# A change to a kernel

A Trainium2 kernel in raw Bass. Each change is traced through the code before it is run; then its result is given, and at the end why.

## The inputs

From the reference program:

~~~python
D_MODEL = 1024
BATCH = 1
SEQ = 128
DEPTH = 2
DEC_BATCH = 1
DEC_SEQ = 256
PAST_LEN = 128
GRID_W = 64
N_EVEN = (DEPTH + 1) // 2
N_ODD = DEPTH // 2
EPS = 1e-6
GLA_HEADS = 4
GLA_DK = D_MODEL // 16
GLA_DV = D_MODEL // 8
GLA_RANK = 16
GLA_CHUNK = 64
GLA_GATE_TAU = 16.0
GMLP_GROUPS = 4
GMLP_DIM = D_MODEL // 8
GMLP_CHUNK = 128
ATT_HEADS = 8
ATT_KV_HEADS = 2
HEAD_DIM = D_MODEL // ATT_HEADS
Q_BLOCK = 128
ROPE_THETA = 10000.0
MOE_GROUPS = 4
MOE_PER_GROUP = 8
N_EXPERTS = MOE_GROUPS * MOE_PER_GROUP
MOE_TOPK = 2
D_EXPERT = D_MODEL // 4
GLA_QK_W = GLA_HEADS * GLA_DK
GLA_V_W = GLA_HEADS * GLA_DV
GMLP_W = GMLP_GROUPS * GMLP_DIM
EVEN_SPLITS = (GLA_QK_W, 2 * GLA_QK_W, 2 * GLA_QK_W + GLA_V_W, 2 * GLA_QK_W + 2 * GLA_V_W,
               2 * GLA_QK_W + 2 * GLA_V_W + GLA_RANK, 2 * GLA_QK_W + 2 * GLA_V_W + 2 * GLA_RANK,
               2 * GLA_QK_W + 2 * GLA_V_W + 2 * GLA_RANK + GMLP_W)
EVEN_MIX = GLA_V_W + GMLP_W
ATT_Q_W = ATT_HEADS * HEAD_DIM
~~~

The reference program's inputs, by name, type and shape:

~~~text
x_prompt: float32 [1, 128, 1024]
x_sample: float32 [1, 256, 1024]
state_gla: float32 [1, 1, 2, 4, 64, 128]
cache_k: float32 [1, 1, 128, 2, 128]
cache_v: float32 [1, 1, 128, 2, 128]
c: float32 [1, 1024]
c_ctx: float32 [1024]
w_mod: float32 [2, 1024, 6144]
b_mod: float32 [2, 6144]
norm1_g: float32 [2, 1024]
norm2_g: float32 [2, 1024]
w_in_even: float32 [1, 1024, 2592]
w_gate_up: float32 [1, 2, 16, 256]
b_gate_up: float32 [1, 2, 256]
gla_norm_g: float32 [1, 128]
w_spatial: float32 [1, 4, 128, 128]
b_spatial: float32 [1, 4, 128]
w_out_even: float32 [1, 1024, 1024]
w_in_odd: float32 [1, 1024, 1536]
q_norm_g: float32 [1, 128]
k_norm_g: float32 [1, 128]
w_out_odd: float32 [1, 1024, 1024]
w_router_group: float32 [2, 1024, 4]
b_router_group: float32 [2, 4]
w_router_expert: float32 [2, 1024, 32]
b_router_expert: float32 [2, 32]
w_exp_gate: float32 [2, 32, 1024, 256]
w_exp_up: float32 [2, 32, 1024, 256]
w_exp_down: float32 [2, 32, 256, 1024]
final_norm_g: float32 [1024]
~~~

## The kernel

This version passes the check below. Parts that the changes do not touch are left out, as marked.

~~~python
from contextlib import ExitStack
import numpy as np
import concourse.bass as bass
from concourse import mybir
P = 128
D = 1024
KC = D // P
NB = 3
T = NB * P
EPS = 1e-6
COLS = 512
RING = 6
# ... lines 13 to 18 left out
N_EXP, PER_GROUP, MOE_GROUPS = 32, 8, 4
F_EXP = D // 4
PAIRS = N_EXP // 2
# ... lines 22 to 25 left out
PLACES = MAX_ROUNDS * PAIRS + 4
# ... lines 27 to 35 left out
def shape_constants():
# ... lines 37 to 56 left out
    return {
        "k_ident": np.eye(P, dtype=np.float32),
        "k_before": (i[:, None] < i[None, :]).astype(np.float32),
        "k_iota": np.broadcast_to(i.astype(np.float32), (P, P)).copy(),
# ... lines 61 to 63 left out
        "k_dest": np.broadcast_to(1.0 + i[:, None, None] + (T * np.arange(2))[None, :, None] + (P * np.arange(NB))[None, None, :],
# ... lines 65 to 105 left out
FIRST, SECOND = weight_chunks()
# ... lines 107 to 120 left out
def build(nc, d, outs):
    ctx = ExitStack()
    sems = {}
    def S(name):
        if name not in sems:
            sems[name] = ctx.enter_context(nc.semaphore(name))
        return sems[name]
    address = {}
    def sb(name, cols, dt=F32, parts=P):
        address[name] = (nc.sbuf_base + 31) // 32 * 32
        return ctx.enter_context(nc.sbuf_tensor(name, [parts, cols], dt))
    with ctx:
        ring = sb("ring", RING * 4096)
        x_t = sb("x", NB * D)
        h_t = sb("h", NB * D)
        ht_t = sb("ht", KC * T)
        gs_t = sb("shift_scale", 4 * D)
        gt_t = sb("gate_rows", 2 * D)
        ar = sb("arena", 11264)
        ident = sb("ident", P)
        before = sb("before", P)
# ... lines 142 to 150 left out
        mod_rows = nc.dram_tensor("mod_rows", (2, 6, 2, D), F32, kind="Internal").ap()
        h_rows = [nc.dram_tensor(f"h_rows_{l}", (T, D), F32, kind="Internal").ap() for l in range(2)]
        X = x_t[:, :].rearrange("p (b n) -> p b n", b=NB)
        H = h_t[:, :].rearrange("p (b n) -> p b n", b=NB)
        HT = ht_t[:, :].rearrange("p (b k t) -> p b k t", b=NB, k=KC)
        GS = gs_t[:, :].rearrange("p (a s n) -> p a s n", a=2, s=2)
        GT = gt_t[:, :].rearrange("p (s n) -> p s n", s=2)
# ... lines 158 to 161 left out
        def bank(b):
            return psum[:, b, :]
        def rounded(name, base, col, cols):
            t = nc.alloc_sbuf_tensor_at(name, [P, cols], F32R, offset=address[base] + 4 * col)
            return t[:, :]
        class View:
            def __init__(self, base):
                self.at, self.base = 0, base
            def __call__(self, cols, pattern=None, parts=P, **sizes):
                v = self.base[0:parts, self.at:self.at + cols]
                self.at += cols
# ... lines 173 to 180 left out
        q_ms, q_rs, q_rt = ([sm(12), sm(12), sm(6)] for _ in range(3))
# ... lines 182 to 184 left out
        mod_part = [vm(COLS) for _ in range(2)]
        bias_rows = vm(P, parts=24)
        bias_cols = vm(24)
        col_tmp, col_gain, col_shift = (vm(16, "p (k s) -> p k s", k=KC) for _ in range(3))
# ... lines 189 to 237 left out
        OT = HT
        vx = View(ar)
        XT = vx(KC * P, "p (k s) -> p k s", k=KC)
        XS = [vx(D) for _ in range(2)]
        Y_HI = rounded("y_top", "arena", vx.at, D)
        in_slot = vx(D)[:, 0:6 * P].rearrange("p (i s) -> p i s", i=6)
        SGM = [vx(256) for _ in range(2)]
        HID = [vx(256) for _ in range(2)]
        HTS = [vx(256, "p (k s) -> p k s", k=2) for _ in range(2)]
# ... lines 247 to 249 left out
        Y_LO = rounded("y_low", "arena", vx.at, D)
        vx(D)
# ... lines 252 to 261 left out
        oh = [vx(NB * 32, "p (b n) -> p b n", b=NB) for _ in range(2)]
# ... lines 263 to 274 left out
        from_row = [vx(1) for _ in range(2)]
        token = [vx(2) for _ in range(2)]
        ACC = ht_t[:, :].rearrange("p (b n) -> p b n", b=NB)
        UPD_M = [XT.rearrange("p k s -> p (k s)")[:, n * 512:(n + 1) * 512] for n in range(2)]
# ... lines 279 to 315 left out
        def _(sp):
# ... lines 317 to 324 left out
            sp.dma_start(ident[:, :], d["k_ident"]).then_inc(S("front_small"), 16)
            sp.dma_start(pick[:, :], d["k_pick"]).then_inc(S("front_small"), 16)
            sp.dma_start(bias_rows[0:16, :], d["b_mod"][0, 0:2 * D].rearrange("(r c) -> r c", c=P)).then_inc(S("front_small"), 16)
# ... lines 328 to 338 left out
            def experts(l, before_first):
# ... lines 340 to 343 left out
                R = rounds_of(sp, l)
                with sp.Fori(1, R * (PAIRS // 2)) as i:
                    for u in range(2):
                        first_expert = sp.snap(((i * 2 + u) % PAIRS) * 2)
# ... lines 348 to 356 left out
                return R
            R = experts(0, lambda slot: used_up(sp, last_in(slot, len(FIRST))))
            sp.wait_ge(S("moe0_gate_up"), R * PAIRS - 1)
            for j in range(2):
                load_chunk(len(FIRST) + j)
            sp.wait_ge(S("moe0_down"), R * (2 * PAIRS) - 2)
            load_chunk(len(FIRST) + 2)
            sp.wait_ge(S("moe0_gate_up"), R * PAIRS)
            for j in range(3, 5):
                load_chunk(len(FIRST) + j)
            sp.wait_ge(S("moe0_down"), R * (2 * PAIRS))
# ... lines 368 to 373 left out
        def _(pool):
            def load(dst, src, sem):
                pool.dma_start(dst, src).then_inc(S(sem), 16)
            def load_rows(u, part, dst, sem):
# ... lines 378 to 380 left out
                pool.dma_start(dst, src.rearrange("(o n) -> o n", o=1).broadcast_to([P, n])).then_inc(S(sem), 16)
            with nc.allow_non_contiguous_dma(reason="small vectors by channel"):
                load(WA, d["w_in_even"][0].rearrange("(k p) n -> p k n", k=KC)[:, :, A_COL:A_COL + 2 * GLA_RANK], "decay_small")
                load(b_gate, d["b_gate_up"][0].rearrange("a (c p) -> p (a c)", p=P), "decay_small")
            pool.memset(WGU, 0.0).then_inc(S("pool_steps"), 1)
            pool.wait_ge(S("pool_steps"), 1)
            for j in range(4):
                for a in range(2):
                    rows = slice(32 * j + a * GLA_RANK, 32 * j + (a + 1) * GLA_RANK)
                    load(WGU[rows, a * QK_W:(a + 1) * QK_W], d["w_gate_up"][0, a], "decay_small")
            pool.wait_ge(S("mod_part_ps"), 3)
            load(WS_RAW, d["w_spatial"][0].rearrange("g t s -> t g s"), "even_first")
            load(MASKS_F32, d["k_masks"].rearrange("p l t -> p (l t)"), "even_first")
            load(before[:, :], d["k_before"], "state_in")
            load(iota[:, :], d["k_iota"], "state_in")
            load(dest, d["k_dest"], "state_in")
# ... lines 397 to 399 left out
            for a in range(2):
                for h in range(GLA_HEADS):
                    r = 64 * (h % 2)
                    load(S0[r:r + 64, a, h, :], d["state_gla"][0, 0, a, h], "state_in")
            load(GLAG, d["gla_norm_g"][0].rearrange("(o n) -> o n", o=1).broadcast_to([P, P]), "state_in")
            def load_router(l):
                with nc.allow_non_contiguous_dma(reason="router weights"):
                    load(WR[:, :, 0:4], d["w_router_group"][l].rearrange("(k p) n -> p k n", k=KC), "router_in")
                    load(WR[:, :, 4:36], d["w_router_expert"][l].rearrange("(k p) n -> p k n", k=KC), "router_in")
                    load(BR[:, 0:4], d["b_router_group"][l].rearrange("(o n) -> o n", o=1), "router_in")
                    load(BR[:, 4:36], d["b_router_expert"][l].rearrange("(o n) -> o n", o=1), "router_in")
# ... lines 411 to 415 left out
            load(spatial_bias, d["b_spatial"][0].rearrange("(o g) t -> o (g t)", o=1), "decay_small")
            def store_rest(group):
                for i in mods(group):
                    pool.wait_ge(S("rest_row_ready"), i - FRONT + 1)
                    _, rows, gains = rest_buffers(i)
# ... lines 421 to 429 left out
            pool.tensor_tensor(sg_all, sg_all, GLAG.rearrange("p (o v) -> p o v", o=1).broadcast_to([P, 12, P]), ALU.mult).then_inc(S("gla_gain_ready"), 1)
# ... lines 431 to 441 left out
            load_rows(1, (0, 2), gs_t[:, :], "rows_in")
            load_router(0)
            def experts(l):
                u = 2 * l + 1
                def M(name):
                    return S(f"moe{l}_{name}")
# ... lines 448 to 476 left out
                    gather(q, q, static=True)
                if l == 0:
                    store_rest("places")
                load_rows(u, (2, 3), gt_t[:, :], "gate_in")
                if l == 0:
                    load_rows(2, (0, 2), gs_t[:, :], "rows_in")
                pool.wait_ge(S("table_ready"), 2 * l + 2)
                R = rounds_of(pool, l)
                with pool.Fori(0, R * (PAIRS // 2)) as i:
                    for v in range(2):
                        pair(i * 2 + v, v)
# ... lines 488 to 493 stand in the diff
            load(CK, d["cache_k"][0, 0].rearrange("t g n -> t (g n)"), "odd_small")
            load(CV, d["cache_v"][0, 0].rearrange("t g n -> t (g n)"), "odd_small")
            load(ROPE, d["k_rope"], "odd_small")
            load(GQ, d["q_norm_g"][0].rearrange("(o n) -> o n", o=1).broadcast_to([P, P]), "odd_small")
            load(GK, d["k_norm_g"][0].rearrange("(o n) -> o n", o=1).broadcast_to([P, P]), "odd_small")
            store_rest("attention")
            load_rows(2, (2, 3), gt_t[:, :], "gate_in")
            pool.wait_ge(S("qk_normed"), 3)
            pool.wait_ge(S("qkv_ready"), 12)
            pool.dma_start(outs["new_cache_k"][0, 0].rearrange("t g n -> t (g n)"), QKV[:, 0, 1024:1280]).then_inc(S("stored"), 16)
            pool.dma_start(outs["new_cache_v"][0, 0].rearrange("t g n -> t (g n)"), QKV[:, 0, 1280:1536]).then_inc(S("stored"), 16)
            pool.wait_ge(S("probs_t_used"), 6)
            load_rows(3, (0, 2), gs_t[:, :], "rows_in")
# ... lines 507 to 513 stand in the diff
                pool.dma_start(dst, H[:, b, :]).then_inc(S("stored"), 16)
            pool.wait_ge(S("stored"), 16 * 9)
        @block.tensor
        def _(pe):
            def chunk(name, n):
                j = CHUNKS.index((name, n))
                pe.wait_ge(S(f"chunk_in_{slot_of(j)}"), 16 * fills_of(j))
                return RC[:, slot_of(j)]
            def turn(b, first_bank, ready, count):
                pe.wait_ge(S(ready), count)
                for half in range(2):
                    for kk in range(4):
                        t = pe.transpose(psum[:, first_bank + half, kk * P:(kk + 1) * P], H[:, b, 4 * half + kk:D:KC], ident[:, :])
                    t.then_inc(S("turned"), 1)
            def turn_flat(b):
                pe.wait_ge(S("h_ready"), 2 * b + 2)
                for half in range(2):
                    for kk in range(4):
                        k = 4 * half + kk
                        t = pe.transpose(psum[:, 2 * b + half, kk * P:(kk + 1) * P], H[:, b, k * P:(k + 1) * P], ident[:, :])
                    t.then_inc(S("turned"), 1)
            def turn_for_router(u, b):
                if b > 0:
                    transposed(u, b - 1)
                for half in range(2):
                    pe.wait_ge(S("h_ready"), 2 * NB * u + 2 * b + half + 1)
                    for kk in range(4):
                        k = 4 * half + kk
                        t = pe.transpose(psum[:, ROUTER_TURN_BANK[u] + half, kk * P:(kk + 1) * P], H[:, b, k * P:(k + 1) * P], ident[:, :])
# ... lines 543 to 546 left out
            def project(to, b, w, cols=COLS):
                for k in range(KC):
                    mm = pe.matmul(psum[:, to, 0:cols], HT[:, b, k, :], w[:, k, :], start=(k == 0), stop=(k == KC - 1))
                return mm
            def project_out(first, last, w, sem):
                for c in range(first, last):
                    b, n = divmod(c, 2)
# ... lines 554 to 596 left out
            pe.transpose(psum[:, 7, 16:40], bias_rows, ident[0:24, 0:24])
# ... lines 598 to 604 left out
            for r in range(2):
                for j in range(4):
                    mm = pe.matmul(psum[32 * j:32 * j + 32, 6, 0:T], WA[:, 4 * r + j, :], HT[:, :, 4 * r + j, :], start=(r == 0), stop=(r == 1))
            mm.then_inc(S("decay_in_ps"), 1)
            def by_channel(to, w, c):
                for k in range(KC):
                    mm = pe.matmul(psum[:, to, 0:T], w[:, k, c * P:(c + 1) * P], HT[:, :, k, :], start=(k == 0), stop=(k == KC - 1))
# ... lines 612 to 619 left out
            def scores(n):
# ... lines 621 to 627 left out
                for i in range(6):
                    for r in range(2):
                        rows = slice(64 * r, 64 * r + 64)
                        b, c = divmod(i, 2)
# ... lines 632 to 634 left out
            def turn_to_end():
# ... lines 636 to 638 left out
                for a in range(2):
                    for jc in range(4):
                        t = pe.transpose(psum[:, (7, 4)[a], jc * P:(jc + 1) * P], E2[:, 2 + a, jc % 2, (jc // 2) * P:(jc // 2 + 1) * P], ident[:, :])
                    t.then_inc(S("sides_turned"), 1)
            def states():
                pe.wait_ge(S("kdt_ready"), 2)
                for a in range(2):
                    for j in range(2):
                        blk = j if a == 0 else 2 * j
                        for h in range(GLA_HEADS):
                            c, r = divmod(h, 2)
# ... lines 650 to 656 left out
            for step in EVEN_PLAN:
# ... lines 658 to 664 left out
                elif step == "wst":
                    pe.wait_ge(S("q_ready"), 1)
                    pe.wait_ge(S("even_first"), 16 * 2)
                    for g in range(GROUPS):
                        t = pe.transpose(psum[:, 4, g * P:(g + 1) * P], WS_RAW[:, g, :], ident[:, :])
# ... lines 670 to 697 left out
            for b in range(NB):
                if b > 0:
                    pe.wait_ge(S("rest_row_ready"), b + 1)
                for h in range(GLA_HEADS):
                    c, r = divmod(h, 2)
# ... lines 703 to 712 left out
            for b in range(NB):
                to = bank((3, 7, 4)[b])
# ... lines 715 to 719 left out
            def out_part(c, first):
                b, n = divmod(c, 2)
                for k in range(4) if first else range(4, KC):
                    mm = pe.matmul(bank(OUT_BANKS[0][c]), HT[:, b, k, :], w[n][:, k, :], start=(k == 4), stop=(k == 3))
                if first:
                    mm.then_inc(S("even_out_ps"), 1)
            def turn_out(b):
                pe.wait_ge(S("o_ready"), b + 1)
                for k in range(4):
                    t = pe.transpose(psum[:, b, k * P:(k + 1) * P], H[:, b, k * P:(k + 1) * P], ident[:, :])
# ... lines 730 to 751 left out
            turn_for_router(1, 0)
            out_part(5, True)
            def experts(l):
                u = 2 * l + 1
                def M(name):
                    return S(f"moe{l}_{name}")
                pe.wait_ge(S("router_in"), 16 * 4 * (l + 1))
                def logits(b):
                    transposed(u, b)
                    to = psum[:, 7, b * 36:(b + 1) * 36]
# ... lines 762 to 771 stand in the diff
                mod_products(mods(f"norm_{u}")[0])
                logits(1)
                turn_for_router(u, 2)
                logits(2).then_inc(S("routing_ps"), 1)
# ... lines 776 to 782 stand in the diff
                for a in range(NB):
                    mm = pe.matmul(psum[:, 6, (a + 1) * 32:4 * 32], ones[:, :], oh_sum[:, a:a + 1, :].broadcast_to([P, NB - a, 32]),
                                   start=False, stop=(a == NB - 1))
                mm.then_inc(S("routing_ps"), 1)
# ... lines 787 to 798 stand in the diff
                mm.then_inc(S("routing_ps"), 1)
                if l == 0:
                    mod_sum(mods("places")[0])
                def turn_rows(q, v, first=False):
                    if first and q == 0:
                        pe.wait_ge(S("rest_row_ready"), mods(f"norm_{u}")[0] - FRONT + 1)
                    pe.wait_ge(M(f"gathered_{v}"), 16 if first else (q - v) * 8 + 16)
                    for half in range(2):
                        for kk in range(4):
                            t = pe.transpose(psum[:, half, kk * P:(kk + 1) * P], XS[v][:, 4 * half + kk:D:KC], ident[:, :])
                        t.then_inc(M("x_ps"), 1)
                def combine(q, v):
# ... lines 811 to 813 left out
                    for c in range(6):
                        b, n = divmod(c, 2)
                        to = bank((6, 7, 4, 5, 6, 7)[c])
                        if c >= 4:
                            pe.wait_ge(M("added"), q * 6 + c - 3)
                        cols = slice(n * 512, (n + 1) * 512)
                        pe.matmul(to, to_token[v][:, b * P:(b + 1) * P], Y_HI[:, cols], start=True, stop=False)
                        pe.matmul(to, to_token[v][:, b * P:(b + 1) * P], Y_LO[:, cols], start=False, stop=True).then_inc(M("back_ps"), 1)
                def pair(q, v, first=False):
# ... lines 823 to 838 left out
                    for k in range(2):
                        t = pe.transpose(psum[:, 3, k * P:(k + 1) * P], HID[v][:, k:256:2], ident[:, :])
                    t.then_inc(M("hidden_ps"), 1)
                    if not first:
                        combine(q - 1, 1 - v)
                    pe.wait_ge(M("hidden_t"), q + 1)
                    pe.wait_ge(M(f"in_{3 * v + 2}"), landed(q, v))
                    if not first:
                        pe.wait_ge(M("added"), q * 6 - 2)
                    for n in range(2):
                        for k in range(2):
                            for e in range(2):
                                mm = pe.matmul(psum[64 * e:64 * e + 64, 4 + n, :], HTS[v][:, k, 64 * e:64 * e + 64],
                                               RD[:, 3 * v + 2, e, k, n * 512:(n + 1) * 512], start=(k == 0), stop=(k == 1))
# ... lines 853 to 859 stand in the diff
                R = rounds_of(pe, l)
                with pe.Fori(1, R * (PAIRS // 2)) as i:
                    for v in range(2):
                        pair(i * 2 + v, v)
                combine(R * PAIRS - 1, 1)
            experts(0)
            gate, gain = mods("norm_2")
            mod_products(gate)
            mod_sum(gate)
            mod_products(gain)
            w = chunk("odd_in", 0)
# ... lines 871 to 883 left out
            for i in range(6):
                part, b = divmod(i, 3)
                if i < 4:
                    pe.wait_ge(S("qkv_ready"), i + 1)
                cols = slice(256 * part, 256 * part + 256)
                project((4 + i) % 8, b, w[:, :, cols], 256).then_inc(S("odd_in_ps"), 1)
# ... lines 890 to 896 left out
            for g in range(KV_HEADS):
                t = pe.transpose(psum[:, 7, g * P:(g + 1) * P], CK[:, g * P:(g + 1) * P], ident[:, :])
            t.then_inc(S("sides_turned"), 1)
            def turn_heads(to, b, cols, heads):
                for h in range(heads):
                    t = pe.transpose(to[:, h * P:(h + 1) * P], QKV[:, b, cols + h * P:cols + (h + 1) * P], ident[:, :])
                return t
            for half in range(2):
# ... lines 905 to 907 left out
                for b in range(NB):
                    turn_heads(bank(3 * half + b), b, 512 * half, 4).then_inc(S("heads_turned"), 1)
            pe.wait_ge(S("heads_t_ready"), 1)
            pe.wait_ge(S("qk_normed"), 3)
            for b in range(NB):
                t = turn_heads(psum[:, 6 + b // 2, (b % 2) * 256:(b % 2) * 256 + 256], b, D, KV_HEADS)
                if b >= 1:
                    t.then_inc(S("heads_turned"), 1)
            def att_scores(i):
                b, g = divmod(i, 2)
# ... lines 918 to 925 left out
            def turn_probs(i):
# ... lines 927 to 929 left out
                for kb in range(1 if i < 2 else 3):
                    for hh in range(4):
                        t = pe.transpose(psum[:, 4 + kb, hh * P:(hh + 1) * P], PR[i % 2][:, hh, kb * P:(kb + 1) * P], ident[:, :])
                t.then_inc(S("probs_turned"), 1)
            def att_values(i):
                b, g = divmod(i, 2)
# ... lines 936 to 939 left out
                for kb in range(blocks):
# ... lines 941 to 944 left out
                    mm = pe.matmul(bank(7), vals, PT[:, kb, :], start=(kb == 0), stop=(kb == blocks - 1))
# ... lines 946 to 960 left out
        def att_out(act, i):
            b, g = divmod(i, 2)
            act.wait_ge(S("probs_t_used"), i + 1)
            act.copy(OT[:, b, 4 * g:4 * g + 4, :], bank(7).rearrange("p (h t) -> p h t", h=4)).then_inc(S("att_out_ready"), 1)
        @block.scalar
        def _(act):
            def norm_block(u, b):
                for n in range(2):
                    if u == 0:
                        act.wait_ge(S("x_loaded"), 32)
                    else:
                        act.wait_ge(S("x_updated"), 2 * NB * (u - 1) + 2 * b + n + 1)
                    cols = slice(n * 512, (n + 1) * 512)
                    a = act.activation(H[:, b, cols], X[:, b, cols], ACT.Square, scale=D ** -0.5, accum_out=ss[:, 2 * b + n:2 * b + n + 1])
                a.then_inc(S("squares"), 1)
                inverse_root(f"norm_{u}_{b}", ms[:, b:b + 1], rs[:, b:b + 1])
# ... lines 977 to 980 left out
            def mod_part_copy(i):
                act.wait_ge(S("mod_part_ps"), 2 * i + 2)
                act.copy(rest_buffers(i)[0], bank(MOD_BANKS[group_of(i)][0])).then_inc(S("mod_part_sb"), 1)
            def mod_row_copy(i):
                part_bank, sum_bank = MOD_BANKS[group_of(i)]
                _, rows, gains = rest_buffers(i)
# ... lines 987 to 996 left out
            def ht_block(u, b, both=True):
                first_bank = 0 if u == 2 else ROUTER_TURN_BANK[u]
                for half in range(2 if both else 1):
                    act.wait_ge(S("turned"), 6 * TURNS.index(u) + 2 * b + half + 1)
                    act.copy(HT[:, b, 4 * half:4 * half + 4, :],
                             bank(first_bank + half).rearrange("p (k t) -> p k t", k=4)).then_inc(S(("ht_top", "ht_low")[half]), 1)
            act.dma_start(X[:, 0, :], d["x_prompt"][0]).then_inc(S("x_loaded"), 16)
            act.dma_start(X[:, 1:3, :], d["x_sample"][0].rearrange("(b p) n -> p b n", p=P)).then_inc(S("x_loaded"), 16)
# ... lines 1005 to 1007 left out
            for b in range(NB):
                norm_block(0, b)
            for i in range(FRONT):
                act.wait_ge(S("mod_part_ps"), 2 * i + 2)
                act.copy(mod_part[i], bank(6)).then_inc(S("mod_part_sb"), 1)
            act.wait_ge(S("columns_ready"), 1)
            for b in range(NB):
                s = min(b, 1)
                act.wait_ge(S("turned"), 2 * b + 1)
                for k in range(4):
                    a = act.activation(HT[:, b, k, :], psum[:, 2 * b, k * P:(k + 1) * P], ACT.Identity, bias=col_shift[:, k, s:s + 1], scale=col_gain[:, k, s:s + 1])
# ... lines 1019 to 1021 left out
            def evacuate(name, dst, b):
                act.wait_ge(S(f"{name}_ps"), b + 1)
                act.copy(dst[:, b, :], bank(5 + b)).then_inc(S(f"{name}_ready"), 1)
# ... lines 1025 to 1047 left out
            for step in EVEN_PLAN:
# ... lines 1049 to 1060 left out
                elif step == "kdt":
                    inverse_root("ln", ln_v, ln_rs)
                    for a in range(2):
                        act.wait_ge(S("sides_turned"), a + 2)
                        act.copy(KDT[:, 4 * a:4 * a + 4, :].rearrange("p i t -> p (i t)"), bank((7, 4)[a])).then_inc(S("kdt_ready"), 1)
# ... lines 1066 to 1090 left out
            for b in range(NB):
                act.wait_ge(S("o_turned"), b + 1)
                act.copy(HT[:, b, 0:4, :], bank(b).rearrange("p (k t) -> p k t", k=4)).then_inc(S("o_ht"), 1)
            def experts(l):
                u = 2 * l + 1
                def M(name):
                    return S(f"moe{l}_{name}")
# ... lines 1098 to 1100 left out
                norm_block(u, 0)
                norm_block(u, 1)
                ht_block(u, 0)
                store_rows(0)
                norm_block(u, 2)
# ... lines 1106 to 1117 left out
                def x_copies(q, first=False):
                    for half in range(2):
# ... lines 1120 to 1122 left out
                        act.copy(XT[:, 4 * half:4 * half + 4, :], bank(half).rearrange("p (k s) -> p k s", k=4)).then_inc(M("x_sb"), 1)
                def pair(q, v, first=False, second=False):
# ... lines 1125 to 1130 left out
                    for n in range(2):
                        act.wait_ge(M("down"), q * 2 + n + 1)
                        if not first and n == 0:
                            act.wait_ge(M("back_ps"), q * 6)
                        act.activation(Y_HI[:, n * 512:(n + 1) * 512], bank(4 + n), ACT.Copy, scale=token[v][:, 1:2]).then_inc(M("y_top"), 1)
# ... lines 1136 to 1138 left out
                R = rounds_of(act, l)
                with act.Fori(1, R * (PAIRS // 2)) as i:
# ... lines 1141 to 1145 left out
            norm_block(2, 0)
# ... lines 1147 to 1149 left out
            norm_block(2, 1)
            mod_row_copy(gain)
            ht_block(2, 1)
            norm_block(2, 2)
            ht_block(2, 2)
            for i in range(12):
                act.wait_ge(S("odd_in_ps"), i + 1)
                if i < 6:
                    n, b = divmod(i, 3)
                    act.copy(QKV[:, b, n * 512:(n + 1) * 512], bank((4, 5, 6, 7, 2, 3)[i])).then_inc(S("qkv_ready"), 1)
# ... lines 1160 to 1162 left out
                part, b = divmod(i - 6, 3)
                act.copy(QKV[:, b, D + 256 * part:D + 256 * part + 256], psum[:, (4 + i - 6) % 8, 0:256]).then_inc(S("qkv_ready"), 1)
# ... lines 1165 to 1171 left out
            for i in range(6):
                half, b = divmod(i, 3)
                act.wait_ge(S("heads_turned"), i + 1)
                act.copy(QT[:, 4 * half:4 * half + 4, b * P:(b + 1) * P],
                         bank(i).rearrange("p (h t) -> p h t", h=4)).then_inc(S("heads_t_ready"), 1)
            act.wait_ge(S("heads_turned"), 7)
            act.copy(KT[:, :, 0:3:2, :], bank(6).rearrange("p (b g t) -> p g b t", b=2, g=2)).then_inc(S("heads_t_ready"), 1)
# ... lines 1179 to 1195 left out
            for b in range(NB):
                norm_block(4, b)
        @block.vector
        def _(dve):
            links = [0]
            def link(ins):
                links[0] += 1
                ins.then_inc(S("dve_links"), 1)
                dve.wait_ge(S("dve_links"), links[0])
            def inverse_root(tag, v, y, t):
# ... lines 1206 to 1209 left out
                link(dve.scalar_tensor_tensor(y, t, 1.5, y, ALU.add, ALU.mult))
            def norm_root(u, b):
                dve.wait_ge(S("squares"), NB * u + b + 1)
                mean, root = ms[:, b:b + 1], rs[:, b:b + 1]
                dve.scalar_tensor_tensor(mean, ss[:, 2 * b:2 * b + 1], EPS, ss[:, 2 * b + 1:2 * b + 2], ALU.add, ALU.add).then_inc(S("mean_squares"), 1)
                inverse_root(f"norm_{u}_{b}", mean, root, rt[:, b:b + 1])
            def norm_block(u, b):
                norm_root(u, b)
                norm_apply(u, b)
            def norm_apply(u, b):
                root = rs[:, b:b + 1]
                if u == 0:
                    dve.tensor_scalar(H[:, b, :], X[:, b, :], root, None, ALU.mult).then_inc(S("h_ready"), 2)
                    return
                dve.wait_ge(S("rows_in"), 16 * u)
                if u == 4:
                    dve.scalar_tensor_tensor(H[:, b, :], X[:, b, :], root, GS[:, 0, 0, :], ALU.mult, ALU.mult).then_inc(S("h_ready"), 1)
                    return
                s = min(b, 1)
                for n in range(2):
                    cols = slice(n * 512, (n + 1) * 512)
                    link(dve.scalar_tensor_tensor(H[:, b, cols], X[:, b, cols], root, GS[:, 1, s, cols], ALU.mult, ALU.mult))
                    dve.tensor_tensor(H[:, b, cols], H[:, b, cols], GS[:, 0, s, cols], ALU.add).then_inc(S("h_ready"), 1)
            def ht_low(u, b, at):
                dve.wait_ge(S("turned"), 6 * TURNS.index(u) + 2 * b + 2)
                dve.tensor_copy(HT[:, b, 4:8, :], bank(at).rearrange("p (k t) -> p k t", k=4)).then_inc(S("ht_low"), 1)
            def update(u, ps, buf):
                dve.wait_ge(S("gate_in"), 16 * (u + 1))
                for c in range(6):
                    b, n = divmod(c, 2)
                    cols = slice(n * 512, (n + 1) * 512)
                    dve.wait_ge(S(ps), c + 1)
                    link(dve.tensor_tensor(buf[n], bank(OUT_BANKS[u][c]), GT[:, min(b, 1), cols], ALU.mult))
                    dve.tensor_tensor(X[:, b, cols], X[:, b, cols], buf[n], ALU.add).then_inc(S("x_updated"), 1)
                    if n == 1:
                        norm_block(u + 1, b)
# ... lines 1246 to 1251 left out
            def over_streams(cols):
                return cols.rearrange("p (k s) -> p k s", s=1).broadcast_to([P, KC, 2])
# ... lines 1254 to 1257 left out
            link(dve.scalar_tensor_tensor(col_tmp, found_columns(7), 1.0, over_streams(bias_cols[:, 8:16]), ALU.add, ALU.add))
            dve.tensor_tensor(col_gain, col_tmp, over_streams(bias_cols[:, 16:24]), ALU.mult)
            dve.wait_ge(S("mod_columns"), 2)
            dve.tensor_tensor(col_shift, found_columns(6), over_streams(bias_cols[:, 0:8]), ALU.add).then_inc(S("columns_ready"), 1)
            dve.wait_ge(S("columns_ready"), 1)
            for b in range(NB):
                s = min(b, 1)
                dve.wait_ge(S("turned"), 2 * b + 2)
                for k in range(4):
                    a = dve.tensor_scalar(HT[:, b, 4 + k, :], psum[:, 2 * b + 1, k * P:(k + 1) * P], col_gain[:, 4 + k, s:s + 1], col_shift[:, 4 + k, s:s + 1],
                                          ALU.mult, ALU.add)
# ... lines 1269 to 1271 left out
            for j in range(4):
                dve.wait_ge(S("decay_ps"), j + 1)
                dve.tensor_scalar(Z[:, j, :], psum[:, j, 0:T], b_gate[:, j:j + 1], None, ALU.add).then_inc(S("z_ready"), 1)
# ... lines 1275 to 1280 left out
            for c in range(2):
                for b in range(NB):
                    blk = slice(b * P, (b + 1) * P)
                    dve.tensor_tensor_scan(BF[:, c, blk], ones[:, :], Z[:, c, blk], 0.0, ALU.mult, ALU.add)
                    a = dve.tensor_tensor_scan(BB[:, c, blk][:, ::-1], ones[:, :], Z[:, 2 + c, blk][:, ::-1], 0.0, ALU.mult, ALU.add)
# ... lines 1286 to 1290 left out
            dve.tensor_tensor(to_f, blocks(BF)[:, :, 0:2, P - 1:P].broadcast_to([P, 2, 2, P]), blocks(BF)[:, :, 0:2, :], ALU.subtract)
            dve.tensor_tensor(to_b, blocks(BB)[:, :, 0:3:2, 0:1].broadcast_to([P, 2, 2, P]), blocks(BB)[:, :, 0:3:2, :], ALU.subtract).then_inc(S("sums_ready"), 1)
            def level_decays(n):
# ... lines 1294 to 1300 left out
                border_f = f[:, :, :, 0, m - 1:m].broadcast_to(shape)
                border_b = g[:, :, :, 1, 0:1].broadcast_to(shape)
# ... lines 1303 to 1308 left out
            def merge(n):
# ... lines 1310 to 1312 left out
                for r in range(2):
                    att = ATT[:, 6 * r:6 * r + 6, :]
                    if n == 0:
                        eye = ident[:, :].rearrange("p (o t) -> p o t", o=1).broadcast_to([P, 6, P])
                        a = dve.scalar_tensor_tensor(att, scores_of(r), 2.0, eye, ALU.mult, ALU.mult)
                    else:
                        mask = masks[:, (n - 1) * P:n * P].rearrange("p (o t) -> p o t", o=1).broadcast_to([P, 6, P])
# ... lines 1320 to 1331 left out
            for n in range(1, 8):
# ... lines 1333 to 1337 left out
                if n == 1:
                    dve.wait_ge(S("sides_turned"), 1)
                    dve.tensor_copy(WST.rearrange("p g t -> p (g t)"), bank(4)).then_inc(S("spatial_ready"), 1)
# ... lines 1341 to 1348 left out
            for i in range(12):
                b, g = divmod(i, 4)
# ... lines 1351 to 1355 left out
            dve.tensor_scalar(ln_v.rearrange("p (i o) -> p i o", o=1), BN[:, :, 7:8], EPS, None, ALU.add).then_inc(S("mean_squares"), 1)
# ... lines 1357 to 1363 left out
            for a_ in range(2):
                for h in range(GLA_HEADS):
                    c, r = divmod(h, 2)
                    rows = slice(64 * r, 64 * r + 64)
                    dec = (dec_f, dec_b)[a_]
                    a = dve.scalar_tensor_tensor(S1[rows, a_, h, :], S0[rows, a_, h, :], dec[rows, c:c + 1],
                                                 psum[rows, (7, 4)[a_], (2 + c) * P:(3 + c) * P], ALU.mult, ALU.add)
            a.then_inc(S("states_ready"), 1)
            inverse_root("ln", ln_v, ln_rs, ln_rt)
            for i in range(12):
                b, g = divmod(i, 4)
# ... lines 1375 to 1379 left out
            for b in range(NB):
                heads = slice(4 * b, 4 * b + 4)
                mean, root = gla_ms[:, heads], gla_rs[:, heads]
                dve.wait_ge(S("o_squares"), b + 1)
                dve.tensor_scalar(mean, mean, 1.0 / GLA_DV, EPS, ALU.mult, ALU.add).then_inc(S("mean_squares"), 1)
                inverse_root(f"gla_{b}", mean, root, gla_rt[:, heads])
                for h in range(GLA_HEADS):
                    cols = slice(h * P, (h + 1) * P)
                    a = dve.scalar_tensor_tensor(H[:, b, cols], psum[:, b, cols], root[:, h:h + 1], SG[:, b, cols], ALU.mult, ALU.mult)
                a.then_inc(S("o_ready"), 1)
                dve.wait_ge(S("spatial_ps"), b + 1)
                dve.tensor_tensor(HT[:, b, 4:8, :], bank((3, 7, 4)[b]).rearrange("p (g t) -> p g t", g=GROUPS), U[:, :, b * P:(b + 1) * P],
                                  ALU.mult).then_inc(S("ob_ready"), 1)
            update(0, "even_out_ps", UPD)
            def experts(l):
                u = 2 * l + 1
                def M(name):
                    return S(f"moe{l}_{name}")
                def wide(v, n):
                    return v.rearrange("p (b o) -> p b o", o=1).broadcast_to([P, NB, n])
                dve.wait_ge(S("routing_ps"), 4 * l + 1)
                link(dve.tensor_copy(LG.rearrange("p b n -> p (b n)"), psum[:, 7, 0:NB * 36]))
                link(dve.tensor_reduce(g_max, LG[:, :, 0:4], AX.X, ALU.max))
                link(dve.tensor_tensor(g_tmp, LG[:, :, 0:4], wide(g_max, 4), ALU.is_equal))
                four = iota[:, 0:4].rearrange("p (o n) -> p o n", o=1).broadcast_to([P, NB, 4])
                link(dve.scalar_tensor_tensor(e_mask[:, :, 0:4], four, -8.0, g_tmp, ALU.add, ALU.mult))
                link(dve.tensor_reduce(g_idx, e_mask[:, :, 0:4], AX.X, ALU.min))
                link(dve.tensor_scalar(g_idx, g_idx, 8.0, None, ALU.add))
# ... lines 1408 to 1410 left out
                of_token = g_idx.rearrange("p (b g n) -> p b g n", g=1, n=1).broadcast_to(shape)
                of_group = iota[:, 0:MOE_GROUPS].rearrange("p (b g n) -> p b g n", b=1, n=1).broadcast_to(shape)
                link(dve.tensor_tensor(e_groups, of_token, of_group, ALU.is_equal))
                link(dve.tensor_scalar(e_mask, e_mask, BIG, -BIG, ALU.mult, ALU.add))
                link(dve.tensor_tensor(e_mask, e_mask, LG[:, :, 4:36], ALU.add))
# ... lines 1416 to 1422 left out
                all32 = iota32.rearrange("p (o n) -> p o n", o=1).broadcast_to([P, NB, 32])
                for j in range(2):
                    a = dve.tensor_tensor(oh[j], all32, top_f[:, :, j:j + 1].broadcast_to([P, NB, 32]), ALU.is_equal)
                link(a)
                dve.tensor_tensor(oh_sum[:, 0:NB, :], oh[0], oh[1], ALU.add).then_inc(S("routing_sb"), 1)
# ... lines 1428 to 1430 left out
                link(dve.scalar_tensor_tensor(odd.rearrange("p (j b) -> p b j", j=2), ef.rearrange("p (j b) -> p b j", j=2), -2.0, top_f, ALU.mult, ALU.add))
# ... lines 1432 to 1436 left out
                for j in range(2):
                    a = dve.tensor_reduce(pos[:, j, :], oh[j], AX.X, ALU.add)
# ... lines 1439 to 1441 left out
                after_round = iota[:, 1:MAX_ROUNDS].rearrange("p (i k) -> p i k", i=1).broadcast_to(shape)
                dve.scalar_tensor_tensor(slot_p, odd, float(HALF), p6, ALU.mult, ALU.add)
                link(dve.scalar_tensor_tensor(passed, p6.rearrange("p (i k) -> p i k", k=1).broadcast_to(shape), 1.0 / HALF, after_round, ALU.mult, ALU.is_ge))
                link(dve.tensor_reduce(i_a, passed, AX.X, ALU.add))
                dve.scalar_tensor_tensor(slot_c, i_a, float(PAIRS), ef, ALU.mult, ALU.add)
                link(dve.scalar_tensor_tensor(slot_p, i_a, float(-HALF), slot_p, ALU.mult, ALU.add))
                def along(v, n):
                    return v.rearrange("p (i n) -> p i n", n=1).broadcast_to([P, 6, n])
                def across(n):
                    return iota[:, 0:n].rearrange("p (i n) -> p i n", i=1).broadcast_to([P, 6, n])
# ... lines 1452 to 1455 left out
                link(dve.tensor_reduce(g_sum, g_tmp, AX.X, ALU.add))
                link(dve.reciprocal(g_prob, g_sum))
                e1 = rival[:, :, 0]
                link(dve.tensor_scalar(g_sum, e1, 1.0, None, ALU.add))
# ... lines 1460 to 1463 left out
                found = psum[:, 5, 0:2]
                link(dve.tensor_scalar(first_tmp, found, 0.0, NOWHERE, ALU.is_equal, ALU.mult))
                link(dve.scalar_tensor_tensor(first_row, found, -1.0, first_tmp, ALU.add, ALU.add))
                link(dve.tensor_scalar(first_tmp, first_row, float(T), float(-T), ALU.is_ge, ALU.mult))
                dve.tensor_tensor(first_row, first_row, first_tmp, ALU.add).then_inc(S("table_ready"), 1)
# ... lines 1469 to 1471 left out
                link(dve.tensor_reduce(n_max, psum[:, 6, NB * 32:4 * 32], AX.X, ALU.max))
                link(dve.scalar_tensor_tensor(n_tmp, n_max.broadcast_to([P, MAX_ROUNDS - 1]), 1.0 / HALF, iota[:, 1:MAX_ROUNDS], ALU.mult, ALU.is_gt))
                link(dve.tensor_reduce(n_rounds, n_tmp, AX.X, ALU.add))
                dve.tensor_copy(rounds.bitcast(U32), n_rounds).then_inc(S("rounds_ready"), 1)
                dve.wait_ge(S("routing_ps"), 4 * l + 4)
                found = psum[:, 7, 0:PLACES]
                dve.tensor_copy(tab[:, 2, :], psum[:, 7, PLACES:2 * PLACES])
                link(dve.tensor_scalar(tab_tmp, found, 0.0, NOWHERE, ALU.is_equal, ALU.mult))
                link(dve.scalar_tensor_tensor(tab[:, 1, :], found, -1.0, tab_tmp, ALU.add, ALU.add))
                link(dve.tensor_scalar(tab_tmp, tab[:, 1, :], float(T), float(-T), ALU.is_ge, ALU.mult))
                dve.tensor_tensor(tab[:, 0, :], tab[:, 1, :], tab_tmp, ALU.add).then_inc(S("table_ready"), 1)
                def add_half(q, c, first=False):
                    b, n = divmod(c, 2)
                    dve.wait_ge(M("back_ps"), q * 6 + c + 1)
                    acc = ACC[:, b, n * 512:(n + 1) * 512]
                    found = bank((6, 7, 4, 5, 6, 7)[c])
                    if first:
                        dve.tensor_copy(acc, found).then_inc(M("added"), 1)
                    else:
                        dve.tensor_tensor(acc, acc, found, ALU.add).then_inc(M("added"), 1)
                def add_back(q, first=False):
                    if not first:
                        dve.wait_ge(M("added"), q * 6)
                    for c in range(6):
                        add_half(q, c, first)
# ... lines 1497 to 1500 left out
                def lookup(q, v, first=False, second=False):
                    static = first or second
                    if not static:
                        dve.wait_ge(M("back_ps"), q * 6 - 6)
# ... lines 1505 to 1509 left out
                    for b in range(NB):
                        dve.tensor_scalar(to_token[v][:, b * P:(b + 1) * P], iota[:, :], float(b * P), token[v][:, 0:1],
                                          ALU.add, ALU.is_equal).then_inc(M("to_token"), 1)
                def split(q, v):
                    for n in range(2):
                        cols = slice(n * 512, (n + 1) * 512)
                        dve.wait_ge(M("y_top"), q * 2 + n + 1)
                        dve.scalar_tensor_tensor(Y_LO[:, cols], bank(4 + n), token[v][:, 1:2], Y_HI[:, cols], ALU.mult, ALU.subtract).then_inc(M("y_low"), 1)
# ... lines 1518 to 1528 left out
                    dve.wait_ge(M("hidden_ps"), q + 1)
                    if not first and not second:
                        dve.wait_ge(M("down"), q * 2 - 2)
                    dve.tensor_copy(HTS[v].rearrange("p k s -> p (k s)"), psum[:, 3, 0:256]).then_inc(M("hidden_t"), 1)
                dve.wait_ge(S("table_ready"), 2 * l + 2)
                pair(0, 0, first=True)
                pair(1, 1, second=True)
                R = rounds_of(dve, l)
                with dve.Fori(1, R * (PAIRS // 2)) as i:
                    for v in range(2):
                        pair(i * 2 + v, v)
# ... lines 1540 to 1563 stand in the diff
                heads_ = KV_HEADS if n == 2 else 4
                dve.wait_ge(S("qkv_ready"), NB * (n + 1))
                if n > 0:
                    dve.wait_ge(S("qk_normed"), n)
                def by_head(v, b=NB):
                    return v.rearrange("p (b h n) -> p b h n", b=b, h=heads_)
                heads = QKV[:, :, n * 512:n * 512 + heads_ * HD].rearrange("p b (h n) -> p b h n", h=heads_)
                sq = by_head(SQ_QK[:, 0:NB * heads_ * HD])
                link(dve.tensor_tensor(sq, heads, heads, ALU.mult))
                link(dve.tensor_reduce(q_ms[n], SQ_QK[:, 0:NB * heads_ * HD].rearrange("p (i n) -> p i n", n=HD), AX.X, ALU.add))
                dve.tensor_scalar(q_ms[n], q_ms[n], 1.0 / HD, EPS, ALU.mult, ALU.add).then_inc(S("mean_squares"), 1)
                inverse_root(f"qk_{n}", q_ms[n], q_rs[n], q_rt[n])
                shape = [P, NB, heads_, HD]
                gain = (GK if n == 2 else GQ).rearrange("p (b h n) -> p b h n", b=1, h=1).broadcast_to(shape)
                link(dve.tensor_tensor(heads, heads, by_head(q_rs[n]).broadcast_to(shape), ALU.mult))
                link(dve.tensor_tensor(heads, heads, gain, ALU.mult))
                x1, x2 = heads[:, 1:3, :, 0:HD:2], heads[:, 1:3, :, 1:HD:2]
                cos, sin = (ROPE[:, :, i, :].rearrange("p b (h n) -> p b h n", h=1).broadcast_to([P, 2, heads_, HD // 2]) for i in range(2))
# ... lines 1582 to 1587 left out
                dve.tensor_tensor(x2, t3, t4, ALU.add).then_inc(S("qk_normed"), 1)
            def score_max(i):
                for pair in range(2):
                    m = att_max[:, i, 2 * pair:2 * pair + 2]
                    dve.wait_ge(S("att_scores_ps"), 2 * i + pair + 1)
                    link(dve.tensor_reduce(m, psum[:, 2 * pair:2 * pair + 2, 0:P if i < 2 else 3 * P], AX.X, ALU.max))
                    dve.tensor_scalar(m, m, -HD ** -0.5, None, ALU.mult).then_inc(S("max_ready"), 1)
            score_max(0)
            for i in range(6):
# ... lines 1597 to 1601 left out
                inv = att_sum[:, i, :].rearrange("p (h o) -> p h o", o=1).broadcast_to([P, 4, n])
# ... lines 1603 to 1611 left out
_INS = ["x_prompt", "x_sample", "state_gla", "cache_k", "cache_v", "c", "c_ctx", "w_mod", "b_mod", "norm1_g", "norm2_g",
        "w_in_even", "w_gate_up", "b_gate_up", "gla_norm_g", "w_spatial", "b_spatial", "w_out_even", "w_in_odd", "q_norm_g",
        "k_norm_g", "w_out_odd", "w_router_group", "b_router_group", "w_router_expert", "b_router_expert", "w_exp_gate",
        "w_exp_up", "w_exp_down", "final_norm_g"]
# ... lines 1616 to 1628 left out
~~~

## The check

Each version is built for the chip and then run in the instruction-level simulator with its race detector on. The run must end, and the outputs must be finite and agree with the reference within bounds. A version can fail by a data race, a semaphore race, a deadlock, NaN or inf, wrong values, a read of memory that it has not written, or a refusal by the build. The simulator fills memory that was never written with NaN and refuses most reads of bytes that still belong to an earlier tile.

## Change 1, to the kernel above

~~~diff
--- before.py
+++ after.py
@@ -488,6 +488,13 @@
                 for v in range(2):
                     pool.wait_ge(M(f"gathered_{v}"), R * 128 + 16)
                 pool.sem_inc(S("pool_waited"), 1)
+                if l == 1:
+                    load(GS[:, 0, 0, :], d["final_norm_g"].rearrange("(o n) -> o n", o=1).broadcast_to([P, D]), "rows_in")
+                for c in range(2, 6):
+                    b, n = divmod(c, 2)
+                    cols = slice(n * 512, (n + 1) * 512)
+                    pool.wait_ge(M("added"), R * (PAIRS * 6) - 5 + c)
+                    pool.tensor_tensor(X[:, b, cols], X[:, b, cols], UPD_M[n], ALU.add).then_inc(S("x_updated"), 1)
             experts(0)
             store_rest("norm_2")
             pool.wait_ge(S("x_updated"), 2 * NB * 2)
@@ -507,7 +514,6 @@
             load_router(1)
             pool.wait_ge(S("stored"), 16 * 6)
             experts(1)
-            load(GS[:, 0, 0, :], d["final_norm_g"].rearrange("(o n) -> o n", o=1).broadcast_to([P, D]), "rows_in")
             for b in range(NB):
                 pool.wait_ge(S("h_ready"), 2 * NB * 4 + b + 1)
                 dst = outs["y_prompt"][0] if b == 0 else outs["y_sample"][0, (b - 1) * P:b * P]
@@ -762,10 +768,6 @@
                     for k in range(KC):
                         pe.matmul(to, HT[:, b, k, :], WR[:, k, :], start=(k == 0), stop=False)
                     return pe.matmul(to, ones[0:1, :], BR, start=False, stop=True)
-                def unread_products(n):
-                    if l == 1:
-                        for _ in range(n):
-                            pe.matmul(bank(3), ident[:, :], HT[:, 0, 0:4, :], start=True, stop=True)
                 pe.wait_ge(S("x_updated"), 2 * NB * (u - 1) + 4)
                 logits(0)
                 turn_for_router(u, 1)
@@ -776,7 +778,6 @@
                 mod_sum(mods(f"norm_{u}")[0])
                 if l == 0:
                     mod_products(mods("router")[0])
-                unread_products(2)
                 pe.wait_ge(S("rows_cleared"), 3 * (l + 1))
                 pe.wait_ge(S("routing_sb"), 3 * l + 1)
                 pe.matmul(psum[:, 6, 0:4 * 32], before[:, :], oh_sum, start=True, stop=False)
@@ -787,12 +788,10 @@
                 if l == 0:
                     mod_sum(mods("router")[0])
                     mod_products(mods("places")[0])
-                unread_products(3)
                 pe.wait_ge(S("routing_sb"), 3 * l + 2)
                 for i in range(6):
                     mm = pe.matmul(psum[:, 5, 0:2], in_slot[:, i, :], in_first[:, i, :], start=(i == 0), stop=(i == 5))
                 mm.then_inc(S("routing_ps"), 1)
-                unread_products(3)
                 pe.wait_ge(S("routing_sb"), 3 * l + 3)
                 for i in range(6):
                     mm = pe.matmul(psum[:, 7, 0:2 * PLACES], in_slot[:, i, :], in_pair[:, i], start=(i == 0), stop=(i == 5))
@@ -853,7 +852,6 @@
                         mm.then_inc(M("down"), 1)
                 def landed(q, v):
                     return (q - v) * 8 + 16
-                unread_products(4)
                 turn_rows(0, 0, first=True)
                 pair(0, 0, first=True)
                 pair(1, 1)
@@ -1540,24 +1538,30 @@
                 dve.wait_ge(M("added"), R * (PAIRS * 6) - 6)
                 dve.wait_ge(S("gate_in"), 16 * (u + 1))
                 dve.wait_ge(M("x_sb"), R * (PAIRS * 2) + 2)
-                def update_block(b):
-                    dve.wait_ge(M("added"), R * (PAIRS * 6) - 4 + 2 * b)
+                def update_first():
+                    dve.wait_ge(M("added"), R * (PAIRS * 6) - 4)
                     for n in range(2):
                         cols = slice(n * 512, (n + 1) * 512)
-                        link(dve.tensor_tensor(UPD_M[n], ACC[:, b, cols], GT[:, min(b, 1), cols], ALU.mult))
-                        dve.tensor_tensor(X[:, b, cols], X[:, b, cols], UPD_M[n], ALU.add).then_inc(S("x_updated"), 1)
+                        link(dve.tensor_tensor(UPD_M[n], ACC[:, 0, cols], GT[:, 0, cols], ALU.mult))
+                        dve.tensor_tensor(X[:, 0, cols], X[:, 0, cols], UPD_M[n], ALU.add).then_inc(S("x_updated"), 1)
+                def gated_sum(b):
+                    for n in range(2):
+                        cols = slice(n * 512, (n + 1) * 512)
+                        c = 2 * b + n
+                        found = bank((6, 7, 4, 5, 6, 7)[c])
+                        dve.wait_ge(M("back_ps"), R * (PAIRS * 6) - 5 + c)
+                        link(dve.tensor_tensor(found, ACC[:, b, cols], found, ALU.add))
+                        dve.wait_ge(S("x_updated"), 2 * NB * u + c - 1)
+                        dve.tensor_tensor(UPD_M[n], found, GT[:, 1, cols], ALU.mult).then_inc(M("added"), 1)
                 last = R * PAIRS - 1
                 add_half(last, 0)
                 add_half(last, 1)
-                update_block(0)
-                add_half(last, 2)
-                add_half(last, 3)
+                update_first()
+                gated_sum(1)
                 norm_block(u + 1, 0)
-                add_half(last, 4)
-                add_half(last, 5)
-                for b in (1, 2):
-                    update_block(b)
-                    norm_block(u + 1, b)
+                gated_sum(2)
+                norm_block(u + 1, 1)
+                norm_block(u + 1, 2)
             experts(0)
             dve.wait_ge(S("odd_small"), 16 * 5)
             for n in range(3):
~~~

### Trace

1. The hunks, in order.
 - Pool, end of `experts(l)`: the `final_norm_g` load into `GS[:, 0, 0, :]` moves inside for `l == 1`. Four Pool `tensor_tensor` adds for c = 2..5 are new. They wait on `M("added")`, read `X` and `UPD_M[n]`, write `X` and increment `x_updated`.
 - Pool, main body: the old `GS` load after `experts(1)` goes.
 - PE, five hunks: `unread_products` and its calls (2, 3, 3, 4) go. It wrote `bank(3)` only when `l == 1`.
 - DVE tail: `update_block` becomes `update_first` (block 0) and `gated_sum(b)` (blocks 1 and 2). The latter adds `ACC` into PSUM banks 4, 5, 6, 7, multiplies by `GT` into `UPD_M[n]`, and increments `added`. The order becomes first, sum 1, norm 0, sum 2, norm 1, norm 2.

2. The counts of `added`. PAIRS is 16, so all rounds give R*96 increments. The wait at the top of the tail is R*96-6. `add_half(last, 0)` and `add_half(last, 1)` bring it to R*96-4, which `update_first` waits for. With R = 1: 90, then 92. `gated_sum(1)` makes 93 and 94, `gated_sum(2)` makes 95 and 96. Pool waits for `R * (PAIRS * 6) - 5 + c`: 93 for c = 2, 94, 95, and 96 for c = 5. Each is exactly the increment on the write of that c. PE's waits for c = 4 and 5 in `combine(last)` are last*6+1 and last*6+2, or 91 and 92, which the two kept `add_half` calls provide. The counts agree.

3. The count of `back_ps`. `add_half` waited for q*6+c+1. With q = R*16-1 that is R*96-5+c. `gated_sum` waits for the same expression, so each bank is read after its matmul pair.

4. The counts of `x_updated`. Base at `experts(l)` is 6*u: 6 for l = 0 (after `update(0)`), 18 for l = 1 (three updates of six). `update_first` gives base+1 and base+2, Pool gives base+3..base+6. `gated_sum` waits for `2 * NB * u + c - 1`: c = 2 base+1, c = 3 base+2, c = 4 base+3, c = 5 base+4. `UPD_M[0]` is read by the block 0, n = 0 add (base+1) and by Pool c = 2 (base+3). `UPD_M[1]` is read at base+2 and base+4. So each overwrite waits for the preceding reader of that half. No WAR is open.

5. Can two engines' increments of `x_updated` meet one wait in either order? Increments base+1 and base+2 are DVE's. Pool's first needs `added` = R*96-3, incremented by a DVE instruction that comes after both, with a `link` wait on the sum between. The Trainium skill (TensorE page, queue depths) gives VectorE a strict FIFO queue, and its VectorE page says that the next op does not start until the pipe is empty. So Pool c = 2 cannot increment ahead of DVE's base+2. Pool's four increments are on one engine, each core doing its shares in order. The value base+3 is therefore always Pool c = 2. It closes, with a small remainder on how the detector views same-engine completions.

6. Who reads the X that Pool writes? ScalarE's `norm_block(u+1, b)` waits for `2 * NB * (u' - 1) + 2 * b + n + 1` with u' = u+1: block 1 at base+3 and base+4, block 2 at base+5 and base+6. These are Pool's c = 2..5. DVE's `norm_apply` reads `X[:, b, :]` after `norm_root` waits for `squares`, which ScalarE increments after its wait and read. DVE is therefore ordered behind Pool through ScalarE. Pool's write against older X accesses: the reads of norm_u are ahead of the DVE instructions that increment `added`, and ScalarE's reads precede `squares`, which DVE waited for. Closed.

7. Is there a cycle among Pool, DVE and ScalarE? DVE: sum 1 (needs PE's `back_ps` and otherwise only its own increments), norm 0 (needs base+1, base+2, `squares`, `rows_in`), sum 2 (needs Pool c = 2, 3). Pool c = 2, 3 need sum 1 only. For l = 1, norm_4 block 0 waits for `rows_in` >= 64, and sum 2 is behind it. Were the `GS` load behind Pool c = 4, that would be a cycle. The load is issued ahead of the Pool loop, so it closes. For l = 0, `load_rows(2, (0, 2), ...)` is issued before the Pool `Fori`, so `rows_in` reaches 32. `store_rest("norm_2")` now follows Pool c = 5. ScalarE's `mod_row_copy(gain)` might need a stored row (lines left out), but it comes after `norm_block(2, 1)`, and Pool c = 4, 5 need only sum 2, which needs norm 0 and Pool c = 2, 3. No edge leads back.

8. The `GS` load. Its old place was straight after `experts(1)` returned, that is, straight after `pool.sem_inc(S("pool_waited"), 1)`. The new one is at the same point in Pool's order, so the relation to norm_3's reads does not change. Those reads of `GS` precede the H rows that the gathers need, and Pool has waited for `gathered_{v}` in full. No race.

9. The PSUM operands. `tensor_tensor(found, ACC, found, ADD)` has one PSUM input and one SBUF input, with fp32 written to PSUM: legal on VectorE by the Trainium skill's PSUM page, which allows one PSUM tensor input and 4-byte writes. The multiply reads `found` after `link`. Pool's operands `X` and `UPD_M` are both SBUF, so the rule against PSUM on GpSimd holds. All shapes are [128, 512]. `GT[:, 1, cols]` equals `min(b, 1)` for b = 1, 2.

10. Bank use by PE afterwards. Each of banks 4..7 now has a second DVE access before `added`. Banks 4 and 5 are finished before norm 0's `h_ready`, and banks 6 and 7 before norm 1's, as the old `add_half` order had it. In the odd projection ScalarE evacuates `(4, 5, 6, 7, 2, 3)[i]`, blocks b = 0, 1, 2, 0. Bank 4 needs HT block 0, thus H block 0, thus sum 1. Banks 6 and 7 come after block 1's. `mod_products(gate)` follows `combine` with no visible wait; its bank is in a left-out line. The old order already had DVE reading banks 4..7 at that time, so a bank there would need its own wait. No printed line shows a conflict.

11. `ACC` shares `ht_t` with `HT`. `gated_sum(b)` does not write ACC, and nothing later reads that sum. It reads ACC block b after the wait for R*96-6, and ScalarE rewrites HT block 0 after norm 0 and block 1 after sum 2. HT block 2 is later still. Closed.

12. The arena after `experts(0)`. Pool now reads `UPD_M` late. Pool's `odd_small` loads follow `pool.wait_ge(S("x_updated"), 2 * NB * 2)`, 12, which is Pool c = 5. ScalarE writes `QKV` only after `norm_block(2, 2)`, which waited for 12. DVE's `SQ_QK` follows `qkv_ready`. `gt_t` is reloaded behind the same 12. Closed.

13. The removed matmuls. `unread_products` had no wait and no increment, and wrote a bank whose result nothing read. The later transposes of `HID` write bank 3 and overwrite. No count moves, and no data is lost.

14. Values. The result is X + (ACC + found) * GT, the same operations in fp32, with PSUM holding the sum instead of SBUF. No difference beyond rounding.

15. Weighing. The riskiest new access is DVE's overwrite of `UPD_M[n]` while Pool may still read it. It is closed by `dve.wait_ge(S("x_updated"), 2 * NB * u + c - 1)`. The remaining doubts are the mixed-engine increments of `x_updated` and left-out lines that might use those banks. The forecast is a pass.

Verdict before the run: it passes the check (chance of passing: 87 in 100).

### Result

The version passed the check. It also gave the right result on a Trainium2 chip.

## Why change 1 passed

A near version deadlocked:

~~~text
DeadlockException: Deadlock detected!
simulate(): machine quiescent with 14 timeline(s) still parked — deadlock:
  Core 0: DVE waits for PL, PL waits for DVE.
  The program has branches, so an instruction said to be still to come may never run.
  Core 0: DVE is stuck at I-4680 (TensorScalarPtr, kernel.py:1223): rows_in (Sem151) is 48 and must be >= 64. PL I-631 (DMACopy, kernel.py:376) would add 16, but comes 2 instructions after I-628, where PL is stuck.
[cut]
~~~

From that version to this one:

~~~diff
--- before.py
+++ after.py
@@ -489,4 +489,6 @@
                     pool.wait_ge(M(f"gathered_{v}"), R * 128 + 16)
                 pool.sem_inc(S("pool_waited"), 1)
+                if l == 1:
+                    load(GS[:, 0, 0, :], d["final_norm_g"].rearrange("(o n) -> o n", o=1).broadcast_to([P, D]), "rows_in")
                 for c in range(2, 6):
                     b, n = divmod(c, 2)
@@ -513,5 +515,4 @@
             pool.wait_ge(S("stored"), 16 * 6)
             experts(1)
-            load(GS[:, 0, 0, :], d["final_norm_g"].rearrange("(o n) -> o n", o=1).broadcast_to([P, D]), "rows_in")
             for b in range(NB):
                 pool.wait_ge(S("h_ready"), 2 * NB * 4 + b + 1)
~~~

The easiest break is the order around `rows_in` in the last expert layer. On DVE, `gated_sum(2)` comes after `norm_block(u + 1, 0)`. With l = 1 that norm is norm 4, which waits `dve.wait_ge(S("rows_in"), 16 * u)`, or 64. Pool's adds for c = 4 and 5 wait for the `added` increments that only `gated_sum(2)` makes.

In this version Pool issues `load(GS[:, 0, 0, :], d["final_norm_g"]...)` under `if l == 1:`, before `for c in range(2, 6):`. The fourth increment of 16 therefore does not depend on those adds.

The near version issues the load after `experts(1)`, behind the adds. Its message shows DVE stuck with `rows_in` at 48, needing 64, and Pool stuck at I-628, with the DMACopy I-631 two instructions later. I-628 is likely the c = 4 add: c = 5 and then the load make two. The only lines that differ are the ones that place this load.

The rule comes from the code and the message: Pool takes its waits in program order, so a load behind a blocked wait is never issued. The other new hazard, overwriting `UPD_M[n]` while Pool reads it, is closed by `dve.wait_ge(S("x_updated"), 2 * NB * u + c - 1)`.

The trace in hindsight. The forecast was right. Step 7 decided it: it names the cycle "Were the `GS` load behind Pool c = 4" and closes it by the load's place, which is what the near version's message shows. Steps 2 and 4 recount correctly: for R = 1, Pool waits for 93 to 96, and the DVE waits are base+1 to base+4.

Step 5 is false in "the next op does not start until the pipe is empty": the VectorE page adds that a next op that is not held starts earlier. The in-order queue and the `link` wait still stand, and the clean run settles that doubt for the simulator's detector.

Step 1 miscounts in "PE, five hunks": the diff has four PE hunks, which remove the definition and four calls, because two of the calls share a hunk. Nothing later in the trace rests on that count.

Step 10 rested on left-out projection lines and on the unseen bank of `mod_products(gate)`. The run met no conflict there.

To carry over. When part of an update moves to an engine that also issues loads, check that each load the other engine waits for before it makes the increments that the moved work waits for is issued ahead of the moved work's waits on that engine, above all in the last layer, where the load may sit after the call.
